# A change to a kernel

A Trainium2 kernel in Tile. Each change is traced through the code before it is run; then its result is given, and at the end why.

## The inputs

From the reference program:

~~~python
D_MODEL = 1024
BATCH = 1
SEQ = 256
DEPTH = 2
N_MIXERS = 2
Q_BLOCK = 128
ROPE_THETA = 10000.0
NORM_EPS = 1e-6
DIFF_HEAD_DIM = 64
DIFF_HEADS = D_MODEL // (2 * DIFF_HEAD_DIM)
DIFF_QK_WIDTH = DIFF_HEADS * 2 * DIFF_HEAD_DIM
DIFF_V_DIM = 2 * DIFF_HEAD_DIM
DIFF_V_WIDTH = DIFF_HEADS * DIFF_V_DIM
MLA_NOPE = 128
MLA_ROPE = 64
MLA_QK_DIM = MLA_NOPE + MLA_ROPE
MLA_V = 128
MLA_HEADS = D_MODEL // MLA_V
MLA_Q_LORA = 3 * D_MODEL // 8
MLA_KV_LORA = D_MODEL // 4
MLA_A_WIDTH = MLA_Q_LORA + MLA_KV_LORA + MLA_ROPE
N_GROUPS = 8
EXPERTS_PER_GROUP = 8
N_EXPERTS = N_GROUPS * EXPERTS_PER_GROUP
TOP_K = 2
EXPERT_FF = D_MODEL // 4
DEPTH_2 = 1
HEAD_DIM = 64
N_HEADS_SWA = D_MODEL // (2 * HEAD_DIM)
N_KV_SWA = max(1, N_HEADS_SWA // 4)
N_HEADS_FOX = D_MODEL // (2 * HEAD_DIM)
WINDOW = 128
BLOCK = 128
D_FF = ((8 * D_MODEL // 3 + 127) // 128) * 128
CONV_WIDTH = 3
EPS = 1e-6
NEG = -1e30
Q_A = N_HEADS_SWA * HEAD_DIM
KV_A = N_KV_SWA * HEAD_DIM
F_B = N_HEADS_FOX
def setup_inputs(seed=0):
    out = dict(first_inputs(seed))
    for name, value in second_inputs(seed + 1).items():
        if name != "x":
            out[name + "_2"] = value
    return out
def setup_inputs(seed=0):
    import zlib
    import numpy as np
    out = dict(_drawn_inputs(seed))
    spreads = {}
    factors = {'diff_lambda_k2': 4.106,
     'mla_q_a_norm': 5.603,
     'mla_kv_a_norm': 2.992,
     'mla_q_norm': 7.694,
     'mla_k_norm': 5.313,
     'moe_b_group': 3.882,
     'moe_b_expert': 3.93,
     'b_ada_2': 3.371,
     'g_attn_2': 7.717,
     'b_f_2': 3.42,
     'sinks_2': 170.309,
     'g_mlp_2': 4.803,
     'conv_b_2': 8.0}
    for name, (base, spread) in spreads.items():
        noise = np.random.default_rng([zlib.crc32(name.encode()), seed]).standard_normal(out[name].shape)
        drawn = base * np.exp(spread * noise) if base else spread * noise
        out[name] = __import__('jax').numpy.asarray(drawn.astype(out[name].dtype))
    for name, factor in factors.items():
        out[name] = (out[name] * factor).astype(out[name].dtype)
    return out
~~~

## The kernel

This version passes the check below. Parts that the changes do not touch are left out, as marked.

~~~python
import math
from contextlib import ExitStack
import concourse.bass as bass
import concourse.tile as tile
from concourse import mybir
from concourse.bass import ds, ts
# ... lines 7 to 12 stand in the diff
AX = mybir.AxisListType
ET = mybir.EngineType
PSUM = bass.MemoryType.PSUM
P = 128
T = 2
D = 1024
KD = 8
EPS = 1e-6
# ... lines 21 to 31 stand in the diff
       ("rb0", 72), ("rb1", 72), ("bf", 8), ("sinks", 8))
def offsets(table):
    o, n = {}, 0
    for name, k in table:
# ... lines 36 to 40 left out
def dram(ap, offset, dims):
    return bass.AP(tensor=ap.tensor, offset=ap.offset + offset, ap=dims)
def view(t, shape):
    v = t[:, :math.prod(shape)]
    if len(shape) == 2:
        v = v.rearrange("p (a b) -> p a b", a=shape[0])
    elif len(shape) == 3:
        v = v.rearrange("p (a b c) -> p a b c", a=shape[0], b=shape[1])
    elif len(shape) == 4:
        v = v.rearrange("p (a b c d) -> p a b c d", a=shape[0], b=shape[1], c=shape[2])
    return v
class Regions:
    def __init__(self, nc, pool, plan):
        self.nc, self.pool, self.plan = nc, pool, plan
        self.free = list(range(REGIONS))
# ... lines 56 to 58 left out
        self.tiles = {}
    def _tile(self, i, dt):
        return self.pool.tile([P, 2048], dt, tag=f"R{i}", name=f"R{i}")
    def take(self, shape, dt=F32):
        i = self.free.pop(0)
        self.keep = max(0, self.keep - 1)
        return view(self._tile(i, dt), shape), i
    def give(self, *ids):
        self.free.extend(ids)
        self.fill()
    def pieces(self, n):
        if n:
            self.spare = [self.free.pop(0) for _ in range(n)]
            self.turn = n + 1
            self.keep = max(0, self.keep - n)
        else:
            ids, self.spare = self.spare, []
            self.give(*ids)
# ... lines 77 to 80 left out
    def want(self, n):
        self.keep = n
        self.fill()
    def fill(self):
        while self.loaded < len(self.plan) and len(self.free) > self.keep:
            key, shape, src = self.plan[self.loaded]
            i = self.free.pop(0)
            whole = self._tile(i, F32)
            v = view(whole, shape)
# ... lines 90 to 96 left out
    def get(self, key):
        return self.tiles[key][0]
    def done(self, *keys):
        for key in keys:
            self.free.append(self.tiles.pop(key)[1])
        self.fill()
# ... lines 103 to 106 left out
def ada_plan(a, add, parts):
    for s in parts:
        for key, k, nk, c0, n in ada_pieces(s):
            add(key, (nk, n), dram(a["w_ada_2"], k * P * 6144 + c0, [[6144, P], [P * 6144, nk], [1, n]]))
            yield
    while True:
# ... lines 113 to 122 stand in the diff
            for j in range(4):
                add(("moe", i, g, nm, j), shape, dram(w, (i * 64 + 4 * g + j) * E1, [[2048, P], [1, 2048]]))
def make_plan(a, stop):
    plan = []
    def add(key, shape, *src):
        plan.append((key, shape, src))
    def rows(name, w, ncol, k0, nk, c0, nc_):
        add(name, (nk, nc_), dram(w, k0 * P * ncol + c0, [[ncol, P], [P * ncol, nk], [1, nc_]]))
    for hf in range(2):
# ... lines 132 to 135 left out
    for _ in range(8):
# ... lines 137 to 151 left out
    every = slice(None)
    ada = ada_plan(a, add, (1, 4))
    for kh in range(2):
        add(("mix", "kv", kh), (4, 264),
            ((every, every, slice(0, 256)),
             dram(w, 4 * kh * P * D_IN + 512, [[D_IN, P], [P * D_IN, 4], [1, 256]])),
            ((every, every, slice(256, 264)),
             dram(w, 4 * kh * P * D_IN + 2304, [[D_IN, P], [P * D_IN, 4], [1, 8]])))
# ... lines 160 to 167 left out
    for _ in range(4):
# ... lines 169 to 179 left out
def staged(n, *stages):
    for step in range(n + len(stages) - 1):
        for s in reversed(range(len(stages))):
            if stages[s] is not None and 0 <= step - s < n:
                stages[s](step - s)
@with_exitstack
def tile_model(ctx: ExitStack, tc: tile.TileContext, a: dict, out: bass.AP, stop: int = 6):
    nc = tc.nc
    V, S, G, PE = nc.vector, nc.scalar, nc.gpsimd, nc.tensor
    cp = ctx.enter_context(tc.tile_pool(name="cp", bufs=1))
    sp = ctx.enter_context(tc.tile_pool(name="sp", bufs=1))
    rp = ctx.enter_context(tc.tile_pool(name="rp", bufs=1))
    pp = ctx.enter_context(tc.tile_pool(name="pp", bufs=1, space=PSUM))
# ... lines 193 to 202 stand in the diff
        return view(sp.tile([P, 1024], dt, tag="t4", name="t4", bufs=4), shape)
    def phase(*shapes):
        room, o, out = sp.tile([P, 1152], F32, tag="phase", name="phase", bufs=1), 0, []
        for shape in shapes:
            out.append(view(room[:, o:], shape))
            o += math.prod(shape)
# ... lines 209 to 215 stand in the diff
        return pp.tile([P, 512], F32, tag="ad", name="ad", bufs=1)
    turn = [0]
    def acc_ps(four):
        turn[0] = (turn[0] + 1) % 4
# ... lines 220 to 222 left out
    def sc_ps():
        return pp.tile([P, 512], F32, tag="sc", name="sc", bufs=2)
    def at_ps():
        return pp.tile([P, 512], F32, tag="at", name="at", bufs=2)
    x = cp.tile([P, T, D], F32, tag="x", name="x")
    for t in range(T):
        nc.sync.dma_start(x[:, t, :], dram(a["x"], t * P * D, [[D, P], [1, D]]))
    con = cp.tile([P, C_N], F32, tag="con", name="con")
    S.dma_start(con[:, 0:C_MASK], a["c_pack"][:, 0:C_MASK])
    vrows = t1((P,))
    S.dma_start(vrows[0:NROWS, :], a["p_rows"])
    bcs = cp.tile([P, NBC], F32, tag="bcs", name="bcs")
    ffng = cp.tile([P, 2, 8], F32, tag="ffng", name="ffng")
    reg = Regions(nc, rp, make_plan(a, stop))
    reg.want(REGIONS - 3)
# ... lines 238 to 252 stand in the diff
    V.memset(one, 1.0)
    ones = one.to_broadcast([P, P])
    def exp_log():
# ... lines 256 to 261 left out
    def vcol(nm, n, off=0):
        return vT[:, VR[nm] + off:VR[nm] + off + n]
    def rsqrt(y, u):
        shp = list(y.shape)
        a1 = sp.tile(shp, F32, tag="rs_a", name="rs_a", bufs=4)
        S.activation(a1, u, AF.Ln)
        S.activation(y, a1, AF.Exp, scale=-0.5)
        a2 = sp.tile(shp, F32, tag="rs_b", name="rs_b", bufs=4)
# ... lines 270 to 272 left out
    def row_norm():
        ss = sb([P, T], "ms_ss", 2)
        S.activation(t4((D,)), x[:, 0, :], AF.Square, accum_out=ss[:, 0:1])
        V.tensor_tensor_reduce(out=t4((D,)), in0=x[:, 1, :], in1=x[:, 1, :], scale=1.0, scalar=0.0,
                               op0=ALU.mult, op1=ALU.add, accum_out=ss[:, 1:2])
        u = sb([P, T], "ms_u", 2)
        V.tensor_scalar(u, ss, 1.0 / D, EPS, op0=ALU.mult, op1=ALU.add)
# ... lines 280 to 288 left out
    def row_inverse(t):
        s = sb([P, 2], "ri_s", 2)
        for hf in range(2):
            S.activation(junk((512,)), x[:, t, ts(hf, 512)], AF.Square, accum_out=s[:, hf:hf + 1])
        u = sb([P, 1], "ri_u", 2)
        V.tensor_scalar(u, s[:, 0:1], 1.0 / D, EPS, op0=ALU.mult, op1=ALU.add)
        V.scalar_tensor_tensor(u, s[:, 1:2], 1.0 / D, u, op0=ALU.mult, op1=ALU.add)
# ... lines 296 to 298 left out
    def split(w):
        shape = tuple(w.shape[1:])
        room = reg.pair()
        if room is None:
            hi, lo = t4(shape, F32R), t4(shape, F32R)
        else:
            hi, lo = view(room[:, 0:1024], shape), view(room[:, 1024:2048], shape)
# ... lines 306 to 309 left out
    def split_to(hi, lo, src, scale=None):
        if scale is None:
            first = S.activation(hi, src, AF.Copy)
            V.tensor_tensor(lo, src, hi.bitcast(F32), op=ALU.subtract)
        else:
            first = S.activation(hi, src, AF.Copy, scale=scale)
# ... lines 316 to 370 left out
        for hf in range(2):
# ... lines 372 to 400 left out
    def gemm_tok(hT, wkeys, ncol, evac, k0=0, beside=None):
# ... lines 402 to 404 left out
        for key, n in wkeys:
            w = reg.get(key)
            step = max(1, 1024 // ncol)
            for b in range(0, n, step):
                m = min(step, n - b)
                ws = split(w[:, b:b + m, :])
# ... lines 411 to 420 left out
    def out_proj(oT, keys, vec=None):
        accs = token_accs()
        gate = None
        for kp in range(4):
# ... lines 425 to 427 left out
            for kk in range(2):
                k = 2 * kp + kk
                ws = split(w[:, kk, :])
# ... lines 431 to 448 left out
    def rope_tables(rt, gq, gk):
        for i, nm in enumerate((gq, gk)):
            g = bc(nm, 64)
            for t in range(T):
                G.tensor_tensor(rt[:, i, t, 0, :], ropec[:, t, 0, :], g, op=ALU.mult)
                G.tensor_tensor(rt[:, i, t, 1, 0:32], ropec[:, t, 1, 0:32], g[:, 32:64], op=ALU.mult)
                G.tensor_tensor(rt[:, i, t, 1, 32:64], ropec[:, t, 1, 32:64], g[:, 0:32], op=ALU.mult)
    def rope(dst, src, rt, i, t, n):
        ta = t2((n, 64))
        tb = t2((n, 64))
        V.tensor_tensor(ta, src, rt[:, i, t, 0:1, :].to_broadcast([P, n, 64]), op=ALU.mult)
        for hf in range(2):
            V.tensor_tensor(tb[:, :, 32 * hf:32 * hf + 32], src[:, :, 32 - 32 * hf:64 - 32 * hf],
                            rt[:, i, t, 1:2, 32 * hf:32 * hf + 32].to_broadcast([P, n, 32]), op=ALU.mult)
        G.tensor_tensor(dst, ta, tb, op=ALU.add)
# ... lines 464 to 468 left out
    QT = ((0, slice(0, 128)), (1, slice(128, 384)))
    def probsT(pc):
# ... lines 471 to 473 left out
        pT = t15()
        S.activation(pT, pt[:, 0:384], AF.Copy)
        return pT
    def probs(ps, m0, m1, scale, negscale, sink=None):
        pr = t15()
        m = sb([P, T], "at_m", 4)
        l = sb([P, T], "at_l", 4)
        nm_ = sb([P, T], "at_nm", 4)
        softmax_scores(ps, pr, m0, m1, [m[:, 0:1], m[:, 1:2]])
        if sink is not None:
            V.tensor_scalar(m, m, scale, sink, op0=ALU.mult, op1=ALU.max)
            V.tensor_scalar(nm_, m, -1.0, None, op0=ALU.mult)
        elif isinstance(negscale, float):
            V.tensor_scalar(nm_, m, negscale, None, op0=ALU.mult)
        else:
            V.tensor_tensor(nm_, m, negscale, op=ALU.mult)
        for t, sl in QT:
            S.activation(pr[:, sl], pr[:, sl], AF.Exp, bias=nm_[:, t:t + 1],
                         scale=scale if isinstance(scale, float) else scale[:, t:t + 1], accum_out=l[:, t:t + 1])
        if sink is not None:
            es = sb([P, T], "at_es", 4)
            S.activation(es, nm_, AF.Exp, bias=sink)
            V.tensor_tensor(l, l, es, op=ALU.add)
        V.reciprocal(l, l)
        for t, sl in QT:
            V.tensor_scalar(pr[:, sl], pr[:, sl], l[:, t:t + 1], None, op0=ALU.mult)
        return pr
    cT = cp.tile([P, 4, 44], F32, tag="cT", name="cT")
    def conv_columns():
        cw = t1((2, P))[0:88]
        G.dma_start(cw, a["p_conv"])
        pt = at_ps()
        for j in range(2):
            PE.transpose(pt[:, 88 * j:88 * j + 88], cw[:, j, :], ident[0:88, 0:88])
        S.activation(cT, pt[:, 0:176].rearrange("p (a b) -> p a b", a=4), AF.Copy)
# ... lines 509 to 514 stand in the diff
        u, rs = row_norm()
        epsp = sb([P, T], "epsp")
        V.tensor_scalar(epsp, u, EPS, None, op0=ALU.mult)
        def factors():
            lt = t1((2, 64))
# ... lines 520 to 523 left out
            V.tensor_reduce(ls, lt, axis=AX.X, op=ALU.add)
# ... lines 525 to 530 left out
        vreg, rv = reg.take((2, T, 512))
        held = [rv]
        oT = None
        state = {}
        for hf in range(2):
            qkreg, rqk = reg.take((2, T, 512))
            held.append(rqk)
            qk = {}
            for n_, nm in enumerate("qk"):
                dst = qkreg[:, n_].rearrange("p t (g d) -> p t g d", g=8)
                sums = sb([P, T, 8], "sums" + nm, 2)
                def ev(t, ps, n_=n_, dst=dst, sums=sums):
                    pv = ps.rearrange("p (g d) -> p g d", g=8)
                    sq = t2((8, 64))
                    S.activation(sq, pv, AF.Square)
                    V.tensor_reduce(sums[:, t, :], sq, axis=AX.X, op=ALU.add)
# ... lines 547 to 565 left out
            if hf == 0:
                o0, ro0 = reg.take((KD, 256), F32R)
                o1, ro1 = reg.take((KD, 256), F32R)
                oT = (o0, o1)
            else:
                reg.give(*hr, held.pop(1))
            def stage_a(hh, qd=qk["q"][0], kd=kd, qs=qs, nqs=nqs):
                qT = t1((256,))
                kT = t1((256,))
# ... lines 575 to 584 left out
                pr = [t15() for _ in range(2)]
                for c in range(2):
                    ps = sc_ps()
                    rsl = slice(64 * c, 64 * c + 64)
                    PE.matmul(ps[:, 0:128], lhsT=qT[rsl, 0:128], rhs=kT[rsl, 0:128], start=True, stop=True)
                    PE.matmul(ps[:, 128:384], lhsT=qT[rsl, 128:256], rhs=kT[rsl, 0:256], start=True, stop=True)
                    softmax_scores(ps, pr[c], cmask, fmask, [m[:, 0, c:c + 1], m[:, 1, c:c + 1]])
                V.tensor_tensor(nm_, m, nqs[:, :, 2 * hh:2 * hh + 2], op=ALU.mult)
                for c in range(2):
                    for t, sl in QT:
                        S.activation(pr[c][:, sl], pr[c][:, sl], AF.Exp, bias=nm_[:, t, c:c + 1],
# ... lines 596 to 605 left out
                state[hh] = (pc, l2)
            def stage_b(hh, v=v):
                pc, l2 = state[hh]
# ... lines 609 to 615 left out
                for t in range(T):
                    S.activation(junk((128,)), po[:, ts(t, P)], AF.Square, accum_out=so[:, t:t + 1])
                o = t1((T, 128))
# ... lines 619 to 623 left out
                state[hh] = (o, ro)
            def stage_c(hh, hf=hf):
                o, ro = state[hh]
# ... lines 627 to 629 left out
                for t in range(T):
                    PE.transpose(pt[:, ts(t, P)], o[:, t, :], ident)
                h = 4 * hf + hh
                split_to(oT[0][:, h, :], oT[1][:, h, :], pt[:, 0:256], sub8)
# ... lines 634 to 645 stand in the diff
            dst = xT[k // 4][:, k % 4, :]
            if k % 2:
                S.activation(dst, ps, AF.Copy)
            else:
# ... lines 650 to 656 stand in the diff
        for t in range(T):
# ... lines 658 to 664 stand in the diff
        h, rh = reg.take((T, KD, P))
        for t in range(T):
            S.activation(h[:, t].rearrange("p k q -> p q k"), x[:, t, :].rearrange("p (q k) -> p q k", k=8),
                         AF.Copy, scale=rs[:, t:t + 1])
        gl = lg[:, :, 0:8]
        el = lg[:, :, 8:72]
# ... lines 671 to 674 left out
        def first_max(src, tag):
            mx = sb([P, T, 1], tag + "mx")
            V.tensor_reduce(mx, src, axis=AX.X, op=ALU.max)
# ... lines 678 to 681 left out
            V.tensor_reduce(mi, eq, axis=AX.X, op=ALU.min)
# ... lines 683 to 686 left out
        for t in range(T):
            V.tensor_tensor(em[:, t], el[:, t].rearrange("p (g e) -> p g e", g=8),
                            goh[:, t, :, None].to_broadcast([P, 8, 8]), op=ALU.mult)
        e1 = sb([P, T, 8], "e1")
        V.tensor_reduce(e1, em.rearrange("p t g e -> p t e g"), axis=AX.X, op=ALU.add)
# ... lines 692 to 697 left out
        for t in range(T):
            V.tensor_tensor(sel[:, t].rearrange("p (g e) -> p g e", g=8), goh[:, t, :, None].to_broadcast([P, 8, 8]),
                            o12[:, t, None, :].to_broadcast([P, 8, 8]), op=ALU.mult)
        pk = at_ps()
        PE.matmul(pk[:, 0:128], lhsT=ustrict, rhs=sel.rearrange("p t e -> p (t e)"), start=True, stop=False,
                  skip_group_check=True)
        PE.matmul(pk[:, 64:128], lhsT=ones, rhs=sel[:, 0, :], start=False, stop=True, skip_group_check=True)
        pc = at_ps()
        PE.matmul(pc[:, 0:64], lhsT=ones, rhs=sel[:, 0, :], start=True, stop=False)
        PE.matmul(pc[:, 0:64], lhsT=ones, rhs=sel[:, 1, :], start=False, stop=True)
        V.scalar_tensor_tensor(rk, sel, -BIG, pk[:, 0:128].rearrange("p (t e) -> p t e", t=2),
                               op0=ALU.mult, op1=ALU.add)
        def combine():
# ... lines 711 to 714 left out
            V.tensor_reduce(gs, ge, axis=AX.X, op=ALU.add)
# ... lines 716 to 728 left out
            for t in range(T):
                V.tensor_tensor(wf[:, t].rearrange("p (g e) -> p g e", g=8),
                                goh[:, t, :, None].to_broadcast([P, 8, 8]),
                                ow[:, t, None, :].to_broadcast([P, 8, 8]), op=ALU.mult)
            cmx = sb([1, 16], "cmx")
            V.tensor_reduce(cmx, pc[0:1, 0:64].rearrange("p (g e) -> p g e", g=16), axis=AX.X, op=ALU.max)
            cnt = sb([1, 16], "cnt", 1, I32)
# ... lines 736 to 748 stand in the diff
            for t in range(T):
                V.tensor_tensor(gm[:, t], sl4, rks[:, t, :, None].to_broadcast([P, 4, 32]), op=ALU.is_equal)
            return gm
        def gather_half(gm, xg, hb):
            pg = sc_ps()
            for k4 in range(4):
                for t in range(T):
                    PE.matmul(pg[:, ts(k4, P)], lhsT=h[:, t, 4 * hb + k4, :], rhs=gm[:, t].rearrange("p a b -> p (a b)"),
                              start=(t == 0), stop=(t == 1))
            V.tensor_tensor(xg[hb], pg.rearrange("p (k n) -> p k n", k=4),
                            gain[:, 4 * hb:4 * hb + 4, None].to_broadcast([P, 4, P]), op=ALU.mult)
        def slots():
            xg = t4((KD, P))
            return [xg[:, 0:4, :], xg[:, 4:8, :]]
        def gather(rks, ov=False):
            gm = one_hot(rks, ov)
            xg = ovx if ov else slots()
            for hb in range(2):
                gather_half(gm, xg, hb)
            return gm, xg
        def scatter_matrix(g, gm, ov=False):
            gw = view(ov4[1], (T, 4, 32)) if ov else t1((T, 4, 32))
            for t in range(T):
                V.tensor_tensor(gw[:, t], gm[:, t], wf[:, t, 4 * g:4 * g + 4, None].to_broadcast([P, 4, 32]),
# ... lines 773 to 779 left out
            sc = ovs if ov else t1((256,), F32R)
            S.activation(sc, ptr[:, 0:256], AF.Copy)
            ws = ovw1 if ov else sb([P, 1], "ws", 2)
            V.tensor_copy(ws, ptr[:, 256:257])
            return sc, ws
        at = []
        def expand(g, nm, pgu, xg):
            ws = [reg.get(("moe", i, g, nm, j)) for j in range(4)]
            at.clear()
            for k in range(KD):
                for j in range(4):
                    gate_up_mm(pgu, xg, k, j, 0 if nm == "g" else 256, ws[j][:, k, :])
        def gate_up_mm(pgu, xg, k, j, co, w):
            mm = PE.matmul(pgu[32 * j:32 * j + 32, co:co + 256], lhsT=xg[k // 4][:, k % 4, 32 * j:32 * j + 32],
                           rhs=w, start=(k == 0 and co == 0), stop=(k == 7), skip_group_check=True)
            at.append(mm.ins)
# ... lines 796 to 802 stand in the diff
            pt = at_ps()
            for k in range(2):
                PE.transpose(pt[:, ts(k, P)], hd.rearrange("p (q k) -> p k q", k=2)[:, k, :], ident)
            hT2 = view(ov4[1], (2, P)) if ov else t1((2, P))
            V.tensor_copy(hT2, pt[:, 0:256].rearrange("p (k n) -> p k n", k=2))
            return hT2
        def down_mm(g, hT2):
            ws = [reg.get(("moe", i, g, "d", j)) for j in range(4)]
            pys = []
            for hf in range(2):
                py = mm_ps()
                for k in range(2):
                    for j in range(4):
                        mm = PE.matmul(py[32 * j:32 * j + 32, :], lhsT=hT2[:, k, 32 * j:32 * j + 32],
                                       rhs=ws[j][:, k, ts(hf, 512)], start=(k == 0), stop=(k == 1))
# ... lines 818 to 829 stand in the diff
                    exp_log()
            return y
        def scatter(hf, sc, y):
            pos = [mm_ps() for _ in range(T)]
            for part in range(2):
                for t in range(T):
                    PE.matmul(pos[t], lhsT=sc[:, ts(t, P)], rhs=y[part], start=(part == 0), stop=(part == 1))
# ... lines 837 to 847 stand in the diff
            pgu = mm_ps()
            for c in range(4):
                for w, co in ((a["moe_w_gate"], 0), (a["moe_w_up"], 256)):
                    for j in range(4):
# ... lines 852 to 862 stand in the diff
            return xg_o, scatter_matrix(g, gm_o, True)
        def hint(what, g, after):
# ... lines 865 to 877 stand in the diff
        last = None
        with tc.manual_schedule(engines={ET.PE}):
            for g in range(15):
                n = nc.values_load(cnt[0:1, g:g + 1], min_val=0, max_val=256) if g else None
                if g:
                    n_, hT2, sc, more = last
                    pys = down_mm(g - 1, hT2)
                    hint("beyond", g - 1, at[-1])
                    ys = [weighted(pys, hf, sc[1]) for hf in range(2)]
                pgu = ad_ps()
                expand(g, "g", pgu, xg)
                if g:
                    for hf in range(2):
                        scatter(hf, sc[0], ys[hf])
                    beyond(g - 1, n_, more)
                    done(g - 1, "d")
                else:
                    done(0, "g")
                expand(g, "u", pgu, xg)
                if g:
                    hint("further", g, at[0])
                hd = hidden(pgu)
                more = None
                if g:
                    with tc.If(n > CAP, label=f"further{i}_{g}"):
                        xg_o, sc_o = further(g)
                        pgu = ad_ps()
                        for nm in "gu":
                            expand(g, nm, pgu, xg_o)
                        more = (hidden_T(hidden(pgu, True), True), sc_o)
                    done(g, "g", "u")
                else:
                    done(0, "u")
                    cnt = combine()
                    n = nc.values_load(cnt[0:1, 0:1], min_val=0, max_val=256)
                sc = scatter_matrix(g, gm)
                gm, xg = one_hot(rk[:, :, 4 * g + 4:4 * g + 8]), slots()
                gather_half(gm, xg, 0)
# ... lines 916 to 922 stand in the diff
            hint("beyond", 14, at[-1])
            ys = [weighted(pys, hf, sc[1]) for hf in range(2)]
            pgu = ad_ps()
            expand(15, "g", pgu, xg)
            for hf in range(2):
                scatter(hf, sc[0], ys[hf])
            beyond(14, n_, more)
            done(14, "d")
# ... lines 931 to 934 left out
            expand(15, "u", pgu, xg)
            hd = hidden(pgu)
            sc = scatter_matrix(15, gm)
            hT2 = hidden_T(hd)
            with tc.If(n > CAP):
                expand(15, "u", pgu_o, xg_o)
                more = (hidden_T(hidden(pgu_o, True), True), sc_o)
            done(15, "g", "u")
            beyond(15, n, more)
# ... lines 944 to 954 stand in the diff
        aT1, ra1 = reg.take((KD, 256), F32R)
        aT = (aT0, aT1)
        sa = sb([P, T, 3], "sa")
        ga = vcol("mla_q_a_norm", 5)
        def columns(j, c0, n, width):
            def ev(t, ps):
                S.activation(junk((n,)), ps[:, 0:n], AF.Square, accum_out=sa[:, t, j:j + 1])
# ... lines 962 to 979 left out
        rt, kpe, pq = phase((2, T, 2, 64), (T, 64), (512,))
# ... lines 981 to 983 left out
        reg.want(6)
        reg.give(*hr)
        normed(0, 0, 384)
        for t in range(T):
            S.activation(aa[:, t, 640:704], aa[:, t, 640:704], AF.Copy, scale=rs[:, t:t + 1])
            S.activation(junk((64,)), aa[:, t, 640:704], AF.Square, accum_out=sa[:, t, 2:3])
            rope(kpe[:, t:t + 1, :], aa[:, t:t + 1, 640:704], rt, 1, t, 1)
        reg.give(raa)
# ... lines 992 to 994 left out
        held = []
        oT = None
        state = {}
        for i in range(2):
            knv, r0 = reg.take((2 * T, 512))
            qnp, r1 = reg.take((2 * T, 512))
            held += [r0, r1]
# ... lines 1002 to 1007 left out
            w = reg.get(("kvb", i))
            for c in range(2):
                ws = split(w[:, :, ts(c, 512)])
                for t in range(T):
                    ps = acc_ps(True)
                    for k in range(2):
                        mm3(ps, [z[:, 3 + k, ts(t, P)] for z in aT], [z[:, k, :] for z in ws], k == 0, k == 1)
# ... lines 1015 to 1031 left out
            for j2 in range(2):
                w = reg.get(("qb", 2 * i + j2))
                accs = [acc_ps(True) for _ in range(T)]
                for b, m in ((0, 2), (2, 1)):
                    ws = split(w[:, b:b + m, :])
                    for kk in range(m):
                        for t in range(T):
                            mm3(accs[t][:, 0:384], [z[:, b + kk, ts(t, P)] for z in aT], [z[:, kk, :] for z in ws],
                                b + kk == 0, b + kk == 2)
                for t in range(T):
                    pv = accs[t][:, 0:384].rearrange("p (h d) -> p h d", h=2)
                    for j in range(2):
                        S.activation(junk((192,)), pv[:, j, :], AF.Square,
# ... lines 1045 to 1047 left out
                reg.done(("qb", 2 * i + j2))
# ... lines 1049 to 1056 left out
            if i == 0:
                o0, ro0 = reg.take((KD, 256), F32R)
                o1, ro1 = reg.take((KD, 256), F32R)
                oT = (o0, o1)
            else:
                reg.give(ra0, ra1)
            def stage_a(h, qp=qp, kp=kp, qn=qn, kn=kn, qs=qs, nqs=nqs):
# ... lines 1064 to 1074 left out
                qT = t1((256,))
                kT = t1((256,))
# ... lines 1077 to 1079 left out
                rsl = slice(64 * (h % 2), 64 * (h % 2) + 64)
# ... lines 1081 to 1084 left out
                state[h] = probs(ps, cmask, fmask, qs[:, :, h], nqs[:, :, h])
            def stage_b(h, vv=vv, i=i):
                pT = probsT(state[h])
                po = at_ps()
                PE.matmul(po[:, 0:256], lhsT=vv[:, 0, h, :], rhs=pT[:, 0:256], start=True, stop=False,
                          skip_group_check=True)
                PE.matmul(po[:, 128:256], lhsT=vv[:, 1, h, :], rhs=pT[:, 256:384], start=False, stop=True,
# ... lines 1092 to 1098 stand in the diff
    def modulated_hT(gname, sc_i, sh_i):
        gm_ = sb([P, 8], "gmod", 2)
        V.scalar_tensor_tensor(gm_, modT[:, sc_i, :], 1.0, vcol(gname, 8), op0=ALU.add, op1=ALU.mult)
        xn, rx = reg.take((T, D))
        for t in range(T):
# ... lines 1104 to 1106 left out
            else:
                first = V.tensor_scalar(xn[:, 1, :], x[:, 1, :], r, None, op0=ALU.mult)
        fence[:] = [first.ins, zero.ins] if gname == "g_attn_2" else [first.ins]
        hT, hr, tr = gained_hT(lambda t, k: xn[:, t, ts(k, P)], gm_, modT[:, sh_i, :])
        fence.append(tr)
        reg.give(rx)
# ... lines 1113 to 1118 stand in the diff
        fl = sb([P, T, 8], "fl")
        qab, r0 = reg.take((2, T, 512))
        kvb, r1 = reg.take((2, T, 512))
        qa, qb, kb, vb = qab[:, 0], qab[:, 1], kvb[:, 0], kvb[:, 1]
# ... lines 1123 to 1152 left out
        o0, ro0 = reg.take((KD, 256), F32R)
        o1, ro1 = reg.take((KD, 256), F32R)
        oT = (o0, o1)
        state = {}
        def pair_T(src):
# ... lines 1158 to 1160 left out
            dst = t1((256,))
            V.tensor_copy(dst, pt[:, 0:256])
            return dst
        def av(po, c, v0, v1, pT):
            rs_ = slice(64 * c, 64 * c + 64)
            PE.matmul(po[rs_, 0:256], lhsT=v0, rhs=pT[:, 0:256], start=True, stop=False, skip_group_check=True)
            PE.matmul(po[rs_, 128:256], lhsT=v1, rhs=pT[:, 256:384], start=False, stop=True, skip_group_check=True)
        def swa_a(h):
            hp, c = divmod(h, 2)
            kv = hp // 2
            if h % 4 == 0:
                state["kT"] = pair_T(lambda t: kd[:, t, 2 * kv:2 * kv + 2, :].rearrange("p a b -> p (a b)"))
            if c == 0:
                state["qT"] = pair_T(lambda t: qa[:, t, ts(hp, P)])
            qT, kT = state["qT"], state["kT"]
            rsl = slice(64 * c, 64 * c + 64)
# ... lines 1177 to 1185 stand in the diff
            if c == 0:
                state["po"] = at_ps()
            pT = probsT(state[h])
            av(state["po"], c, va[:, 0, hp // 2, :], va[:, 1, hp // 2, :], pT)
            if c == 1:
                split_to(oT[0][:, hp, :], oT[1][:, hp, :], state["po"][:, 0:256])
        def fox_a(h):
            hp, c = divmod(h, 2)
            if c == 0:
                state["fqT"] = pair_T(lambda t: qb[:, t, ts(hp, P)])
                state["fkT"] = pair_T(lambda t: kb[:, t, ts(hp, P)])
            qT, kT = state["fqT"], state["fkT"]
            rsl = slice(64 * c, 64 * c + 64)
# ... lines 1199 to 1204 left out
            state[h] = probs(ps, cmask, fmask, 0.125, -0.125)
        def fox_b(h):
            hp, c = divmod(h, 2)
            if c == 0:
                state["po"] = at_ps()
            pT = probsT(state[h])
            av(state["po"], c, vb[:, 0, ts(h, 64)], vb[:, 1, ts(h, 64)], pT)
            if c == 1:
                split_to(oT[0][:, 4 + hp, :], oT[1][:, 4 + hp, :], state["po"][:, 0:256])
# ... lines 1214 to 1216 left out
        reg.give(*hr)
        staged(8, fox_a, None, fox_b)
        reg.want(2)
        reg.give(r0, r1)
        out_proj(oT, [("mix_out", kh) for kh in range(4)], vec=2)
        return (ro0, ro1)
    def mlp(held):
        reg.want(4)
        reg.give(*held)
        hT, hr = modulated_hT("g_mlp_2", 4, 3)
        gf, rgf = reg.take((D,))
        G.dma_start(gf, dram(a["g_final_2"], 0, [[0, P], [1, D]]))
        accs = token_accs()
        state = {}
        def up(j):
            i, j2 = divmod(j, 2)
            ps = sc_ps()
            us = t2((2, 256))
            for b in range(2):
                ws = split(reg.get(("up", b, i))[:, :, ts(j2, P)])
                for k in range(KD):
                    mm3(ps[:, ts(b, 256)], [z[:, k, :] for z in ws], [z[:, k, :] for z in hT], k == 0, k == KD - 1)
            if j == 2:
                fence.clear()
            for b in range(2):
                c = 22 * b + j
                pv = ps[:, ts(b, 256)]
                S.activation(us[:, b, :], pv, AF.Identity, scale=cT[:, 2, c:c + 1], bias=cT[:, 3, c:c + 1])
# ... lines 1245 to 1251 left out
            first = split_to(hs[0], hs[1], us[:, 0, :])
# ... lines 1253 to 1256 left out
        def down(j):
# ... lines 1258 to 1261 left out
            ws = split(reg.get(("down", i))[:, j2, :])
            for t in range(T):
                for hf in range(2):
                    mm3(accs[t][hf], [z[:, ts(t, P)] for z in hs], [z[:, ts(hf, 512)] for z in ws],
                        j == 0, j == NFF - 1)
            if j2 == 1:
                reg.done(("up", 0, i), ("up", 1, i), ("down", i))
# ... lines 1269 to 1275 left out
        add_to_x(accs, state["gate"])
        for t in range(T):
            xg = t4((D,))
            for hf in range(2):
                G.tensor_tensor(xg[:, ts(hf, 512)], x[:, t, ts(hf, 512)], gf[:, ts(hf, 512)], op=ALU.mult)
            r = row_inverse(t)
            xo = t4((D,))
            V.tensor_scalar(xo[:, 0:512], xg[:, 0:512], r, None, op0=ALU.mult)
            S.activation(xo[:, 512:D], xg[:, 512:D], AF.Copy, scale=r)
            for hf in range(2):
                nc.sync.dma_start(dram(out, t * P * D + 512 * hf, [[D, P], [1, 512]]), xo[:, ts(hf, 512)])
    held = diff_attention()
    if stop >= 2:
        moe(0, held)
    if stop >= 3:
        held = mla()
    if stop >= 4:
        moe(1, held)
    if stop >= 5:
        held = mixer()
    if stop >= 6:
        mlp(held)
    else:
        for t in range(T):
            nc.sync.dma_start(dram(out, t * P * D, [[D, P], [1, D]]), x[:, t, :])
_WEIGHTS = ['x', 'diff_w_in', 'diff_w_out', 'mla_w_a', 'mla_w_qb', 'mla_w_kvb', 'mla_w_out', 'moe_w_group',
            'moe_w_expert', 'moe_w_gate', 'moe_w_up', 'moe_w_down', 'w_ada_2', 'b_ada_2', 'w_in_2', 'w_out_2',
            'w_up_2', 'w_down_2', 'g_final_2']
def _arrays(inputs):
    import numpy as np
    f = np.float32
    c = {n: np.ascontiguousarray(inputs[n]) for n in _WEIGHTS}
    small = {n: np.asarray(inputs[n]) for n in inputs if n not in _WEIGHTS}
# ... lines 1309 to 1314 left out
    for i in range(2):
        small[f"rb{i}"] = np.concatenate([small["moe_b_group"][i], small["moe_b_expert"][i]])
    small["bf"], small["sinks"] = small["b_f_2"], small["sinks_2"]
    c["p_rows"] = np.concatenate([small[n].reshape(k, P) for n, k in ROWS])
    c["p_bc"] = np.concatenate([small[n].reshape(k) for n, k in BCS])
    c["p_ffn"] = np.ascontiguousarray(small["ffn_norm"].reshape(2, P, 8).transpose(1, 0, 2))
    conv = np.concatenate([small["conv_w_2"].reshape(-1, P), small["conv_b_2"].reshape(-1, P)])
    c["p_conv"] = np.ascontiguousarray(conv.reshape(2, 88, P).transpose(1, 0, 2))
    i = np.arange(P)
# ... lines 1324 to 1330 stand in the diff
    cos, sin = np.cos(ang).astype(f), np.sin(ang).astype(f)
    tab = np.stack([np.concatenate([cos, cos], 1), np.concatenate([-sin, sin], 1)], axis=1)
    pack[:, C_ROPE:C_ROPE + 256] = tab.reshape(T, P, 128).transpose(1, 0, 2).reshape(P, 256)
    pack[:, C_US:C_US + P] = i[:, None] < i[None, :]
    pack[:, C_UI:C_UI + P] = i[:, None] <= i[None, :]
    pack[:, C_IOTA:C_IOTA + 32] = np.arange(32) - BIG
    pack[:, C_IOTA + 32:C_IOTA + 40] = np.arange(8)
    d = (i[:, None] - i[None, :]).astype(f)
# ... lines 1339 to 1345 stand in the diff
    import numpy as _np
    import concourse.bacc as _bacc
    import concourse.tile as _tile
# ... lines 1349 to 1352 left out
    for name, a in _arrays(inputs).items():
        arrays[f"in_{name}_dram"] = a
        args[name] = nc.dram_tensor(f"in_{name}_dram", a.shape, _mybir.dt.from_np(a.dtype),
# ... lines 1356 to 1361 left out
~~~

## The check

Each version is built for the chip and then run in the instruction-level simulator with its race detector on. The run must end, and the outputs must be finite and agree with the reference within bounds. A version can fail by a data race, a semaphore race, a deadlock, NaN or inf, wrong values, a read of memory that it has not written, or a refusal by the build. The simulator fills memory that was never written with NaN and refuses most reads of bytes that still belong to an earlier tile. Tile gives a tile its slot at its first write; tiles of one tag take their slots in the order in which the code first writes them, while other ready work may be reordered; a deadlock over slots is found when the kernel is built. The race detector takes semaphore waits and drains, with what follows from them, as order. Queue order serves between TensorE's matmuls and transposes, except in the row-tile case below; on another engine it does not order a compute instruction's write after an earlier compute instruction's read, whatever the distance. It also counts as data races, when nothing orders them, two engines on one PSUM bank and 32-partition quadrant, reads included; two matmuls from different row tiles of one tiling mode into one bank and quadrant; and two Pool instructions in which different Q7 cores both read or both write the same 16 partitions, the cores being counted from each operand's start partition. A wait on an engine's compute instruction covers its earlier compute instructions. Most reads of SBUF or PSUM bytes last written under another tensor's name are refused, padding included.

## Change 1, to the kernel above

~~~diff
--- before.py
+++ after.py
@@ -7,6 +7,7 @@
 from concourse._compat import with_exitstack
 F32 = mybir.dt.float32
 F32R = mybir.dt.float32r
+BF16 = mybir.dt.bfloat16
 I32 = mybir.dt.int32
 AF = mybir.ActivationFunctionType
 ALU = mybir.AluOpType
@@ -21,11 +22,11 @@
 NEG = -1e30
 BIG = 1000.0
 CAP = 32
-REGIONS = 16
+REGIONS = 19
 FF2 = 2816
 NFF = 22
 D_IN = 2312
-C_ID, C_MASK, C_ROPE, C_US, C_UI, C_IOTA, C_DIST, C_N = 0, 128, 512, 768, 896, 1024, 1064, 1448
+C_ID, C_MASK, C_ROPE, C_US, C_UI, C_IOTA, C_DIST, C_N = 0, 128, 384, 640, 768, 896, 936, 1192
 ROWS = (("attn_norm", 16), ("ffn_norm", 16), ("g_attn_2", 8), ("g_mlp_2", 8), ("c_2", 8), ("diff_subln", 1),
         ("mla_q_a_norm", 3), ("mla_kv_a_norm", 2), ("mla_q_nope", 1), ("mla_k_nope", 1))
 BCS = (("lq1", 64), ("lk1", 64), ("lq2", 64), ("lk2", 64), ("dq", 64), ("dk", 64), ("mq", 64), ("mk", 64),
@@ -113,10 +114,6 @@
         yield
 def moe_plan(a, add, i):
     E1 = 1024 * 256
-    every = slice(None)
-    add(("wr", i), (8, 72),
-        ((every, every, slice(0, 8)), dram(a["moe_w_group"], i * D * 8, [[8, P], [1024, 8], [1, 8]])),
-        ((every, every, slice(8, 72)), dram(a["moe_w_expert"], i * D * 64, [[64, P], [8192, 8], [1, 64]])))
     for g in range(16):
         for nm, w, shape in (("g", a["moe_w_gate"], (8, 256)), ("u", a["moe_w_up"], (8, 256)),
                              ("d", a["moe_w_down"], (2, 1024))):
@@ -193,10 +190,20 @@
     ctx.enter_context(tc.manual_schedule(engines={ET.SP}))
     def sb(shape, tag, bufs=1, dt=F32):
         return sp.tile(shape, dt, tag=tag, name=tag, bufs=bufs)
+    slots_of = {}
+    def open_slots():
+        (a_, ia), (b_, ib), (c_, ic) = [reg.take((2048,)) for _ in range(3)]
+        slots_of[512] = [0, [a_[:, ts(n, 512)] for n in range(4)] + [c_[:, 1536:2048]]]
+        slots_of[384] = [0, [b_[:, ts(n, 384)] for n in range(5)] + [c_[:, ts(n, 384)] for n in range(3)]]
+        return ia, ib, ic
+    def slot(n):
+        s = slots_of[n]
+        s[0] = (s[0] + 1) % len(s[1])
+        return s[1][s[0]]
     def t2(shape):
-        return view(sp.tile([P, 512], F32, tag="t2", name="t2", bufs=5), shape)
+        return view(slot(512), shape)
     def t15():
-        return sp.tile([P, 384], F32, tag="t15", name="t15", bufs=8)
+        return slot(384)
     def t1(shape, dt=F32):
         return view(sp.tile([P, 256], dt, tag="t1", name="t1", bufs=9), shape)
     def t4(shape, dt=F32):
@@ -209,7 +216,7 @@
         assert o <= 1152
         return out
     def junk(shape):
-        return view(sp.tile([P, 512], F32, tag="junk", name="junk", bufs=1), shape)
+        return view(sp.tile([P, 512], BF16, tag="junk", name="junk", bufs=1), shape)
     def mm_ps():
         return pp.tile([P, 512], F32, tag="mm", name="mm", bufs=3)
     def ad_ps():
@@ -238,15 +245,15 @@
     nc.sync.dma_start(con[:, C_MASK:C_N], a["c_pack"][:, C_MASK:C_N])
     nc.sync.dma_start(bcs, dram(a["p_bc"], 0, [[0, P], [1, NBC]]))
     nc.sync.dma_start(ffng, a["p_ffn"])
-    reg.want(9)
+    reg.want(12)
     ident = con[:, C_ID:C_ID + P]
-    cmask = con[:, C_MASK:C_MASK + 128]
-    fmask = con[:, C_MASK + 128:C_MASK + 384]
+    fmask = con[:, C_MASK:C_MASK + 256]
+    cmask = fmask[:, 128:256]
     ropec = con[:, C_ROPE:C_ROPE + 256].rearrange("p (t s d) -> p t s d", t=T, s=2)
     ustrict = con[:, C_US:C_US + P]
     uincl = con[:, C_UI:C_UI + P]
     iota = con[:, C_IOTA:C_IOTA + 40]
-    dist = con[:, C_DIST:C_DIST + 384]
+    dist = con[:, C_DIST:C_DIST + 256]
     def bc(name, n):
         return bcs[:, BC[name]:BC[name] + n]
     one = cp.tile([P, 1], F32, tag="one", name="one")
@@ -509,6 +516,7 @@
     lam_init = 0.8 - 0.6 * math.exp(-0.3 * 0)
     def diff_attention():
         reg.pieces(2)
+        rings = open_slots()
         hT, hr, _ = gained_hT(lambda t, k: x[:, t, ts(k, P)], vcol("attn_norm", 8))
         rt, = phase((2, T, 2, 64))
         rope_tables(rt, "dq", "dk")
@@ -634,12 +642,20 @@
             staged(4, stage_a, None, stage_b, stage_c)
         Ada(0).step(8)
         conv_columns()
-        reg.give(*held)
+        reg.give(*held, *rings)
+        router_weights(0)
         out_proj(oT, [("diff_out", kh) for kh in range(4)])
         reg.pieces(0)
         return (ro0, ro1)
+    router = {}
+    def router_weights(i):
+        room, = phase((1152,))
+        wr = view(room[:, 144:], (8, 72))
+        G.dma_start(wr[:, :, 0:8], dram(a["moe_w_group"], i * D * 8, [[8, P], [1024, 8], [1, 8]]))
+        G.dma_start(wr[:, :, 8:72], dram(a["moe_w_expert"], i * D * 64, [[64, P], [8192, 8], [1, 64]]))
+        router[i] = room, wr
     def moe(i, held):
-        reg.want(1)
+        reg.want(2)
         reg.give(*held)
         xT = [t4((4, 256)) for _ in range(2)]
         def ev(k, ps):
@@ -650,7 +666,7 @@
                 V.tensor_copy(dst, ps)
         transposed(lambda t, k: x[:, t, ts(k, P)], ev)
         u, rs = row_norm()
-        wr = reg.get(("wr", i))
+        room, wr = router[i]
         V.tensor_tensor(wr, wr, vcol("ffn_norm", 8, 8 * i)[:, :, None].to_broadcast([P, 8, 72]), op=ALU.mult)
         pl = at_ps()
         plv = pl.rearrange("p (t n) -> p t n", t=2)[:, :, 0:72]
@@ -658,7 +674,8 @@
             for k in range(KD):
                 PE.matmul(plv[:, t, :], lhsT=xT[k // 4][:, k % 4, ts(t, P)], rhs=wr[:, k, :],
                           start=(k == 0), stop=(k == KD - 1))
-        lg, em, sel, rk, wf = phase((T, 72), (T, 8, 8), (T, 64), (T, 64), (T, 64))
+        lg, em, sel, rk, wf = [view(room[:, o:], shape) for o, shape in (
+            (0, (T, 72)), (144, (T, 8, 8)), (272, (T, 64)), (400, (T, 64)), (528, (T, 64)))]
         for t in range(T):
             V.scalar_tensor_tensor(lg[:, t, :], plv[:, t, :], rs[:, t:t + 1], bc(f"rb{i}", 72),
                                    op0=ALU.mult, op1=ALU.add)
@@ -736,13 +753,12 @@
             V.tensor_copy(cnt, cmx)
             return cnt
         sl4 = iota[:, 0:32][:, None, :].to_broadcast([P, 4, 32])
-        reg.done(("wr", i))
-        ovx = [t2((4, P)) for _ in range(2)]
-        ovy = [sp.tile([P, 512], F32R, tag="t2", name="t2", bufs=5) for _ in range(2)]
-        ovw = t2((512,))
+        ov, rov = reg.take((2048,))
+        ovx = [view(ov[:, ts(hb, 512)], (4, P)) for hb in range(2)]
+        ovw = ov[:, 1024:1536]
         ovs = sb([P, 256], "ovs", 1, F32R)
         ovw1 = sb([P, 1], "ovw1")
-        ov4 = [t15() for _ in range(4)]
+        ov4 = [ov[:, o:o + 256] for o in (1536, 1792, 1280, 1024)]
         r2 = sb([P, T, 4], "r2")
         def one_hot(rks, ov=False):
             gm = view(ov4[0], (T, 4, 32)) if ov else t1((T, 4, 32))
@@ -796,7 +812,7 @@
         def hidden(pgu, ov=False):
             hid = ov4[3][:, 0:256] if ov else t1((256,))
             S.activation(hid, pgu[:, 0:256], AF.Silu)
-            hd = ov4[0][:, 0:256] if ov else t1((256,))
+            hd = ov4[2][:, 0:256] if ov else t1((256,))
             V.tensor_tensor(hd, hid, pgu[:, 256:512], op=ALU.mult)
             return hd
         def hidden_T(hd, ov=False):
@@ -818,12 +834,10 @@
                         at.append(mm.ins)
                 pys.append(py)
             return pys
-        def weighted(pys, hf, ws, ov=False, tables=False):
-            if ov:
-                y = ovy
-            else:
+        def weighted(pys, hf, ws, room=None, tables=False):
+            if room is None:
                 room = t4((2, 512), F32R)
-                y = [room[:, 0, :], room[:, 1, :]]
+            y = [room[:, 0, :], room[:, 1, :]]
             ins = split_to(y[0], y[1], pys[hf], ws)
             if tables:
                 with tc.issue_after(ins):
@@ -837,11 +851,11 @@
             for t in range(T):
                 xs = x[:, t, ts(hf, 512)]
                 V.tensor_tensor(xs, xs, pos[t], op=ALU.add)
-        def down_more(g, hT2, sc):
+        def down_more(g, hT2, sc, room):
             pys = down_mm(g, hT2)
             for hf in range(2):
-                scatter(hf, sc[0], weighted(pys, hf, sc[1], True))
-        def more_rounds(g):
+                scatter(hf, sc[0], weighted(pys, hf, sc[1], room))
+        def more_rounds(g, room):
             V.tensor_scalar(r2, r2, float(CAP), None, op0=ALU.subtract)
             gm, xg = gather(r2, True)
             sc = scatter_matrix(g, gm, True)
@@ -852,11 +866,11 @@
                         G.dma_start(ovw, dram(w, (i * 64 + 4 * g + j) * 1024 * 256 + c * 512, [[2048, P], [1, 512]]))
                         for kk in range(2):
                             gate_up_mm(pgu, xg, 2 * c + kk, j, co, ovw[:, ts(kk, 256)])
-            down_more(g, hidden_T(hidden(pgu, True), True), sc)
-        def rounds(g, n, first):
+            down_more(g, hidden_T(hidden(pgu, True), True), sc, room)
+        def rounds(g, n, first, room):
             with tc.If(n > first * CAP):
                 with tc.For_i(0, (n - first * CAP + CAP - 1) // CAP, 1):
-                    more_rounds(g)
+                    more_rounds(g, room)
         def further(g):
             V.tensor_scalar(r2, rk[:, :, 4 * g:4 * g + 4], float(CAP), None, op0=ALU.subtract)
             gm_o, xg_o = gather(r2, True)
@@ -865,13 +879,14 @@
             with tc.issue_after(after):
                 tc.mark_branch_hint_location(f"{what}{i}_{g}", hint="LikelyTaken", engines=(ET.PE,))
         def beyond(g, n, more):
+            room = t4((2, 512), F32R)
             with tc.If(n > CAP, label=f"beyond{i}_{g}"):
                 if g:
-                    down_more(g, *more)
-                    rounds(g, n, 2)
+                    down_more(g, *more, room)
+                    rounds(g, n, 2, room)
                 else:
                     V.tensor_copy(r2, rk[:, :, 0:4])
-                    rounds(0, n, 1)
+                    rounds(0, n, 1, room)
         def done(g, *names):
             reg.done(*[("moe", i, g, nm, j) for nm in names for j in range(4)])
         gm, xg = gather(rk[:, :, 0:4])
@@ -916,7 +931,7 @@
                 hT2 = hidden_T(hd)
                 gather_half(gm, xg, 1)
                 last = (n, hT2, sc, more)
-            reg.want(8)
+            reg.want(11)
             n = nc.values_load(cnt[0:1, 15:16], min_val=0, max_val=256)
             n_, hT2, sc, more = last
             pys = down_mm(14, hT2)
@@ -944,11 +959,12 @@
             pys = down_mm(15, hT2)
             for hf in range(2):
                 scatter(hf, sc[0], weighted(pys, hf, sc[1], tables=hf == 0))
-        reg.want((7, 9)[i])
+        reg.want((10, 12)[i])
         done(15, "d")
-        reg.give(rh)
+        reg.give(rh, rov)
     def mla():
         reg.pieces(2)
+        rings = open_slots()
         hT, hr, _ = gained_hT(lambda t, k: x[:, t, ts(k, P)], vcol("attn_norm", 8, 8))
         aa, raa = reg.take((T, 704))
         aT0, ra0 = reg.take((KD, 256), F32R)
@@ -1092,7 +1108,8 @@
                           skip_group_check=True)
                 split_to(oT[0][:, 4 * i + h, :], oT[1][:, 4 * i + h, :], po[:, 0:256])
             staged(4, stage_a, None, stage_b)
-        reg.give(*held)
+        reg.give(*held, *rings)
+        router_weights(1)
         out_proj(oT, [("mla_out", kh) for kh in range(4)])
         reg.pieces(0)
         return (ro0, ro1)
@@ -1113,6 +1130,7 @@
         return hT, hr
     def mixer():
         reg.pieces(2)
+        open_slots()
         hT, hr = modulated_hT("g_attn_2", 1, 0)
         kd, va, nfT = phase((T, 4, 64), (T, 2, 64), (256,))
         nfT = nfT[0:8, :]
@@ -1177,9 +1195,9 @@
             ps = sc_ps()
             PE.matmul(ps[:, 0:128], lhsT=qT[rsl, 0:128], rhs=kT[rsl, 0:128], start=True, stop=True)
             PE.matmul(ps[:, 128:384], lhsT=qT[rsl, 128:256], rhs=kT[rsl, 0:256], start=True, stop=True)
-            bias = t15()
+            bias = t1((256,))
             G.tensor_scalar(bias, dist, -8.0 * 2.0 ** (-8.0 * (h + 1) / 8), None, op0=ALU.mult)
-            state[h] = probs(ps, bias[:, 0:128], bias[:, 128:384], 0.125, -0.125,
+            state[h] = probs(ps, bias[:, 128:256], bias, 0.125, -0.125,
                              sink=bc("sinks", 8)[:, h:h + 1])
         def swa_b(h):
             hp, c = divmod(h, 2)
@@ -1324,7 +1342,7 @@
     pack = np.zeros((P, C_N), f)
     pack[:, C_ID:C_ID + P] = np.eye(P, dtype=f)
     causal = np.where(i[None, :] <= i[:, None], 0.0, NEG).astype(f)
-    pack[:, C_MASK:C_MASK + 384] = np.concatenate([causal, np.zeros((P, P), f), causal], axis=1)
+    pack[:, C_MASK:C_MASK + 256] = np.concatenate([np.zeros((P, P), f), causal], axis=1)
     pos = np.arange(T * P, dtype=f)
     inv = (f(1.0) / (f(10000.0) ** (np.arange(0, 64, 2, dtype=f) / f(64)))).astype(f)
     ang = pos[:, None] * inv[None, :]
@@ -1339,7 +1357,7 @@
     far = f(1e30)
     diag = np.where(d >= 0, d, far)
     off = np.where(d < 0, d + P, far)
-    pack[:, C_DIST:C_DIST + 384] = np.concatenate([diag, off, diag], axis=1)
+    pack[:, C_DIST:C_DIST + 256] = np.concatenate([off, diag], axis=1)
     c["c_pack"] = pack
     return c
 def kernel(**inputs):
~~~

### Trace

1. Hunks in order.
- `BF16` added; `REGIONS` 16 to 19; `C_*` offsets shrink.
- `("wr", i)` leaves the plan.
- `t2`/`t15` become ring views of three regions from `open_slots`.
- `junk` becomes BF16.
- `want` 9 to 12; `cmask` lies inside `fmask`; `dist` is 256 wide.
- `diff_attention` and `mla` open and give rings and call `router_weights`; `mixer` opens rings and keeps them.
- `router_weights` DMAs into `room[:, 144:]` of tag `phase`.
- `moe`: `want(2)`; `lg, em, sel, rk, wf` are views of `room`; `ovx`, `ovw`, `ov4` are views of one region; `hd` moves to `ov4[2]`; `ovy` is replaced by a `t4` room taken in `beyond`; wants rise by 3; `rov` is given.
- `swa_a`: `bias` moves to `t1`; the host pack matches.

2. SBUF bytes per partition. The Trainium skill page "SBUF — State Buffer" gives about 208 KiB usable. Added: 3 × 8192 = 24576. Removed: `t2` 5 × 2048 = 10240, `t15` 8 × 1536 = 12288, `junk` 1024, `con` 256 × 4 = 1024. The sum removed is 24576, so the net change is 0.

3. Constants. Mask 128..384, rope 384..640, US 640..768, UI 768..896, iota 896..936, dist 936..1192 = `C_N`. The pack is `[zeros, causal]`, so `fmask[:, 128:256]` is causal and `fmask` equals the old last 256 columns. `dist` is `[off, diag]`, so `bias[:, 128:256]` is diag for tile 0 and `bias` is `[off, diag]` for tile 1. The values match the old ones.

4. Ring layout. The 512 ring is `a_` 0..2048 plus `c_` 1536..2048, five slots. The 384 ring is `b_` 0..1920 plus `c_` 0..1152, eight slots. They are disjoint and the counts equal the old `bufs`. A ring wraps in code order with no release check: does a slot return while still needed?
- Diff attention, `staged(4, stage_a, None, stage_b, ...)`: `pr` takes 2 per head, and `pc` is read two steps later. Lines 596 to 605 and 609 to 615 are left out. If `pc` is one more `t15`, a step takes 3 + 1 = 4 slots. Order: a0, a1, b0, a2, b1. Between pc(0) and the `pT` of b0 lie 3 takes; between pc(1) and b1 lie 1 + 3. Both are below 8.
- `mla` and the mixer take `pr` and `pT`, 2 per step, live over two steps.
- `rope`: `ta`, `tb` are consumed by the next `G.tensor_tensor`.
- `mlp`: `us = t2((2, 256))` feeds `split_to(hs[0], hs[1], us[:, 0, :])` within `up(j)`.
No printed value outlives its ring.

5. Order on a reused ring slot. The new write and the old read are accesses of one tile. Tile records write-after-read from the tile's access history and emits the waits the releases used to give. Each slot is written under the new tile `R{i}` before it is read: `S.activation(sq, ...)`, `V.tensor_tensor(ta, ...)`, `S.activation(pT, ...)`.

6. Region counts. At start, `want(16)` loads 3 and `want(12)` loads 4 more, leaving 12 free. `pieces(2)` leaves 10 with keep 10; `open_slots` leaves 7 with keep 7, the old figure 9 − 2. The wants before `mla` and `mixer` also rise by 3. In `moe`, `want(2)` covers `h` and `ov`. The MoE stage holds `h`, `ov` and up to 17 weight regions, against 15 before. The mixer never gives its rings, so `mlp` works with 16 regions as before. No `free.pop(0)` runs dry on the printed lines.

7. `router_weights`. `wr` spans `room` 144..720 ≤ 1152. The two DMAs cover columns 0:8 and 8:72 of all eight rows, so `V.tensor_tensor(wr, wr, ...)` reads only written bytes. `phase` has `bufs=1`, so the first DMA waits for the readers of `rt` (and `kpe`, `pq`), which are attention stages written earlier in the code. Pool instructions ahead in the queue do not depend on `room`, so no cycle forms. The two DMAs write disjoint bytes.

8. `room` aliasing. `lg` 0..144 is clear of `wr`. `em` 144..272, `sel` 272..400, `rk` 400..528 and `wf` 528..656 overlay it. Is `wr` overwritten before the router matmuls read it? `em` reads `el`, which comes from `lg`, which reads `plv` after the last matmul of that tile. The Trainium skill page "TensorE: Matmul & The Clock Gate" states that matmuls end in program order. `em[:, t]` also needs `goh`, reduced over both tiles of `lg`. That dependency closes the question.

9. `ov` layout: `ovx` 0..1024, `ovw` 1024..1536, `ov4[0]` 1536..1792, `ov4[1]` 1792..2048, `ov4[2]` 1280..1536, `ov4[3]` 1024..1280. One `more_rounds` trip:
- `gm` goes to `ov4[0]`, `xg` to `ovx`, `gw` to `ov4[1]`.
- 32 DMAs go into `ovw`, each read by two matmuls.
- `hid` and `hd` then overwrite `ovw`; both read `pgu`, so they follow its last matmul.
- - `hT2` overwrites `gw`, already read in `scatter_matrix`.
- On the next trip the DMA overwrites `hd` after the loop's back-edge barrier.
In `further`, `hT2` in `ov4[1]` lives until `beyond(g)` in the next trip of g, and `further(g+1)` comes after it. For g = 15, lines 931 to 934 are left out; the printed `beyond(14)` precedes them.

10. First write inside a branch. `ov` and the `t4` room are first written only inside `tc.If`, as were `ovx` and `ovy`. Every read of them lies in a branch that follows the write under the same condition `n > CAP`. With 512 picks over 64 experts the mean is 8; skewed biases may take the branch, and step 9 covers that path.

11. `t4` pressure, `bufs=4`. In trip g the takes are `ys[0]`, `ys[1]`, the `beyond` room, then `slots()` for the next `xg`. At `beyond(g-1)` the live tiles are `xg(g)`, needed by the later `expand(g, "u")`, the two `ys`, and the new room: exactly 4. The `ys` are read by `scatter` before the block. The next `slots()` needs one slot, freed by `ys[0]`. In trip g+1, `ys` take the slots of the old `ys[1]`, room or `xg`, all finished earlier in code. For g = 15 the live tiles at `beyond(15)` are at most `xg` and the room, and the two last `weighted` rooms follow. No slot cycle appears. The room is F32R like `ovy`, and `split_to` writes both halves before `scatter`.

12. `junk` in BF16. `S.activation(junk(...), ..., AF.Square, accum_out=...)` writes BF16 to SBUF, which is legal for ScalarE. The Trainium skill page "ScalarE activation tables: per-element evaluation and per-set limits" says the accumulator adds the fp32 results. The targets `s`, `so`, `sa` come from `sb` with F32. Nothing printed reads `junk`. Whether the builder's low-precision check also looks at the main output, the Trainium skill does not say.

13. `bias` in `t1`, `bufs=9`. Per head the takes are `bias`, at times `qT` and `kT`. `kT` lives four heads, but `bias` is released after `softmax_scores` and slots come from the free pool. At most about four are held at once. The Pool write covers all 128 partitions from partition 0, each core on its own 16.

14. Weighing. No fault certain on every schedule was found. Possible ones, in the order met: a builder refusal on the BF16 `junk` or on the `t4` room first written inside a branch; then a ring wrap in unprinted stage lines. The riskiest new access is the room written in `down_more` with four `t4` tiles live. It is closed by `scatter(hf, sc[0], ys[hf])` standing before `beyond(g - 1, n_, more)`. The version is expected to pass.

Verdict before the run: it passes the check (chance of passing: 66 in 100).

### Result

The version passed the check.

## Why change 1 passed

A near version deadlocked:

~~~text
DeadlockException: Deadlock detected!
Tile phase_10284 (needed by I-10285, InstTensorTensor from kernel.py::460) is waiting for a slot of tag 'phase' (without tag= or offset=, a tile's tag is its name) of pool 'sp' (bufs=1); all of that tag's slots are held by phase_1330.
Tile t4_2394 (needed by I-2375, BassTileConditionalBlock from kernel.py::881) is waiting for a slot of tag 't4' (without tag= or offset=, a tile's tag is its name) of pool 'sp' (bufs=4); only 1 of that tag's slots is held (by t4_2261), but this control-flow block can't start until as many are free as its body uses.
[cut]
~~~

From that version to this one:

~~~diff
--- before.py
+++ after.py
@@ -835,6 +835,7 @@
                 pys.append(py)
             return pys
-        def weighted(pys, hf, ws, tables=False):
-            room = t4((2, 512), F32R)
+        def weighted(pys, hf, ws, room=None, tables=False):
+            if room is None:
+                room = t4((2, 512), F32R)
             y = [room[:, 0, :], room[:, 1, :]]
             ins = split_to(y[0], y[1], pys[hf], ws)
@@ -851,9 +852,9 @@
                 xs = x[:, t, ts(hf, 512)]
                 V.tensor_tensor(xs, xs, pos[t], op=ALU.add)
-        def down_more(g, hT2, sc):
+        def down_more(g, hT2, sc, room):
             pys = down_mm(g, hT2)
             for hf in range(2):
-                scatter(hf, sc[0], weighted(pys, hf, sc[1]))
-        def more_rounds(g):
+                scatter(hf, sc[0], weighted(pys, hf, sc[1], room))
+        def more_rounds(g, room):
             V.tensor_scalar(r2, r2, float(CAP), None, op0=ALU.subtract)
             gm, xg = gather(r2, True)
@@ -866,9 +867,9 @@
                         for kk in range(2):
                             gate_up_mm(pgu, xg, 2 * c + kk, j, co, ovw[:, ts(kk, 256)])
-            down_more(g, hidden_T(hidden(pgu, True), True), sc)
-        def rounds(g, n, first):
+            down_more(g, hidden_T(hidden(pgu, True), True), sc, room)
+        def rounds(g, n, first, room):
             with tc.If(n > first * CAP):
                 with tc.For_i(0, (n - first * CAP + CAP - 1) // CAP, 1):
-                    more_rounds(g)
+                    more_rounds(g, room)
         def further(g):
             V.tensor_scalar(r2, rk[:, :, 4 * g:4 * g + 4], float(CAP), None, op0=ALU.subtract)
@@ -879,11 +880,12 @@
                 tc.mark_branch_hint_location(f"{what}{i}_{g}", hint="LikelyTaken", engines=(ET.PE,))
         def beyond(g, n, more):
+            room = t4((2, 512), F32R)
             with tc.If(n > CAP, label=f"beyond{i}_{g}"):
                 if g:
-                    down_more(g, *more)
-                    rounds(g, n, 2)
+                    down_more(g, *more, room)
+                    rounds(g, n, 2, room)
                 else:
                     V.tensor_copy(r2, rk[:, :, 0:4])
-                    rounds(0, n, 1)
+                    rounds(0, n, 1, room)
         def done(g, *names):
             reg.done(*[("moe", i, g, nm, j) for nm in names for j in range(4)])
~~~

The tightest place is tag `t4`, `bufs=4`, at the conditional block in `beyond`. The deciding rule comes from the message. As the message puts it, this control-flow block cannot start until as many slots of tag `t4` are free as its body uses.

In the near version `weighted` ran `room = t4((2, 512), F32R)` on every call. For `g` above 0 the body of `beyond` calls `weighted` twice through `down_more` and twice more through `rounds` and `more_rounds`, so it needs all four slots. The message shows one slot held by `t4_2261`. That is likely `xg` from `slots()`, still read by `expand(g, "u", pgu, xg)` after the block, so it cannot be freed first. The wait of `phase_10284` on `phase_1330` is likely downstream: the router `room` stays held while `moe` is stuck.

This version takes one `room = t4((2, 512), F32R)` before `with tc.If(n > CAP, label=f"beyond{i}_{g}")` and passes it down. `if room is None:` then skips the take, so `weighted` creates no `t4` tile inside the block. `room` is still first written there, so the body needs at most one slot, and with `xg` alone held three of the four are free. The kernel before the change was protected the same way, with `ovy` taken outside the branch.

No chip run is shown.

The trace in hindsight. The trace found the right place but named the wrong closing line. Step 11 is false in "exactly 4": the message shows one `t4` tile held at the block, since the `scatter` calls before it release the `ys`. It also did not weigh the slots that the block's body needs before it can start.

Step 14 is false in "It is closed by `scatter(hf, sc[0], ys[hf])` standing before `beyond(g - 1, n_, more)`". The near version's diff leaves that order alone, and it deadlocked. The closing line is the take of `room` before `tc.If`, which cuts the `t4` slots that the body needs from four to at most one: as step 10 says, `room` is first written inside the block.

Steps 4 (`pc`), 8 (`goh`), 9 (`gw`) and 12 (`so`) rested on left-out lines; step 13's "about four" was a guess.

The pass settles that the build accepts BF16 `junk` and `room`. No run shows whether the overflow branches were taken.

To carry over. When a change moves a `tile()` call of a pooled tag into or out of a `tc.If` body, count every tile of that tag first written in the whole body, nested loops included. Where a tile of that tag that the body does not use stays live across the block, compare it with `bufs` minus the tiles that stay live across the block.
